# Mixer block: neighborhood attention, bidirectional gated linear attention, and squared-ReLU MLP

A Trainium2 kernel in Tile, and a series of changes to it. Each change is traced through the code, then its result is given.

The kernel normalises 1536 tokens (512 of sequence `P`, 1024 of `S`), transposes them into `u_hi` and `u_lo`, and projects them with TensorE matmuls on float32r high and low parts. `Ring` loads weights through raw slots on SP and splits them on ScalarE and VectorE into a few live slots, and `run_dense` interleaves these projections with a side generator: `norm_side`, then `gla_all`, then `na_all`. Intermediate results go through DRAM tiles such as `glak_d` and `nao_d`. A last phase with pool `p2` merges the two branches by sigmoid gates and runs the output projection, the MLP and the final norm in two groups of 768 tokens. Tile derives the waits from the accesses to each tile, and a slot passes to the next tile of its tag once all uses of the earlier one are over.

## The inputs

The reference program's inputs, by name, type and shape:

~~~text
x_prompt: float32 [1, 512, 1024]
x_sample: float32 [1, 1024, 1024]
norm_mix_g: float32 [1, 1024]
w_in: float32 [1, 1024, 5152]
b_in: float32 [1, 5152]
na_rpb: float32 [1, 8, 15, 31]
gk_fwd_w: float32 [1, 16, 256]
gk_fwd_b: float32 [1, 256]
gk_bwd_w: float32 [1, 16, 256]
gk_bwd_b: float32 [1, 256]
gla_norm_g: float32 [1, 128]
w_br_na: float32 [1, 512, 1024]
w_br_gla: float32 [1, 512, 1024]
w_out: float32 [1, 1024, 1024]
norm_mlp_g: float32 [1, 1024]
w_up: float32 [1, 1024, 4096]
w_down: float32 [1, 4096, 1024]
norm_final_g: float32 [1024]
~~~

## The kernel

This version passes the check below.

~~~python
from contextlib import ExitStack
import numpy as np
import concourse.bass as bass
import concourse.tile as tile
from concourse import mybir
from concourse._compat import with_exitstack
F32 = mybir.dt.float32
F32R = mybir.dt.float32r
I32 = mybir.dt.int32
AF = mybir.ActivationFunctionType
ALU = mybir.AluOpType
PSUM = bass.MemoryType.PSUM
DRAM = bass.MemoryType.DRAM
NT = 1536
EPS = 1e-6
NEG = -1.0e30
SEQ_OFF = {"P": 0, "S": 512}
SEQ_LEN = {"P": 512, "S": 1024}
GRP = [(0, 3), (1, 4), (3, 4), (5, 3)]
def view(ap, off, dims):
    return bass.AP(tensor=ap.tensor, offset=ap.offset + off, ap=[list(ap.ap[0])] + [list(d) for d in dims])
class Ring:
    def __init__(self, nc, raw, rawtag, nraw, pool, tag, nslots, items):
        self.nc, self.raw, self.pool, self.items = nc, raw, pool, items
        self.rawtag, self.tag, self.nraw, self.nslots = rawtag, tag, nraw, nslots
        self.loaded, self.parts = [], []
    def load(self):
        i = len(self.loaded)
        t = self.raw.tile([128, 1024], F32, tag=self.rawtag, bufs=self.nraw, name=f"{self.tag}r{i}")
        self.nc.sync.dma_start(t, self.items[i])
        self.loaded.append(t)
    def split(self):
        i = len(self.parts)
        t = self.loaded[i]
        hi = self.pool.tile([128, 1024], F32R, tag=self.tag + "h", bufs=self.nslots, name=f"{self.tag}h{i}")
        lo = self.pool.tile([128, 1024], F32R, tag=self.tag + "l", bufs=self.nslots, name=f"{self.tag}l{i}")
        self.nc.scalar.activation(hi, t, AF.Copy)
        self.nc.vector.tensor_tensor(lo, t, hi.bitcast(F32), op=ALU.subtract)
        self.parts.append((hi, lo))
    def fill(self, live):
        n = len(self.items)
        while True:
            if len(self.loaded) < n and len(self.loaded) - len(self.parts) < self.nraw:
                self.load()
            elif len(self.parts) < len(self.loaded) and len(self.parts) - live < self.nslots:
                self.split()
            else:
                return
    def get(self, i):
        return self.parts[i]
@with_exitstack
def tile_trunk(ctx: ExitStack, tc: tile.TileContext, d: dict, y: bass.AP):
    nc = tc.nc
    V, A, G, T, SP = nc.vector, nc.scalar, nc.gpsimd, nc.tensor, nc.sync
    dr = ctx.enter_context(tc.tile_pool(name="dr", bufs=1, space=DRAM))
    glaq_d = dr.tile([256, NT], F32, name="glaq_d")
    glak_d = dr.tile([256, NT], F32, name="glak_d")
    glav_d = dr.tile([NT, 512], F32, name="glav_d")
    glag_d = dr.tile([NT, 512], F32, name="glag_d")
    naq_d = dr.tile([512, NT], F32, name="naq_d")
    nak_d = dr.tile([512, NT], F32, name="nak_d")
    nav_d = dr.tile([12, 128, 512], F32, name="nav_d")
    gate_d = dr.tile([2048, NT], F32, name="gate_d")
    nao_d = dr.tile([512, NT], F32, name="nao_d")
    go_d = dr.tile([NT, 512], F32, name="go_d")
    cst = ctx.enter_context(tc.tile_pool(name="cst", bufs=1))
    raw = ctx.enter_context(tc.tile_pool(name="raw", bufs=1))
    rngp = ctx.enter_context(tc.tile_pool(name="rng", bufs=1))
    psp = ctx.enter_context(tc.tile_pool(name="psp", bufs=2, space=PSUM))
    uid = [0]
    def ps(tag):
        uid[0] += 1
        return psp.tile([128, 512], F32, tag=tag, name=f"ps{tag}{uid[0]}")
    ST = {"lr": 4, "q0": 0, "q1": 1, "k0": 2, "k1": 3}
    items, where = [], {}
    def add(name, *aps):
        where[name] = len(items)
        items.extend(aps)
    def add_mv(b):
        add(f"mv{b}", d["wmv"][2 * b], d["wmv"][2 * b + 1])
    for n in ("lr", "q0", "k0"):
        add(n, d["wst"][ST[n]])
    add_mv(0)
    add_mv(4)
    add("q1", d["wst"][1])
    add("k1", d["wst"][3])
    add_mv(1)
    add_mv(5)
    add_mv(2)
    add_mv(3)
    for i in range(8):
        add(f"na{i}", d["wst"][5 + i])
    for i in range(16):
        add(f"gate{i}", d["wst"][13 + i])
    for g in range(2):
        for i in range(8):
            add(f"br{g}.{i}", d["wbr"][i])
        for i in range(4):
            add(f"out{g}.{i}", d["wout"][2 * i], d["wout"][2 * i + 1])
        for i in range(32):
            add(f"up{g}.{i}", d["wup"][i])
    ring = Ring(nc, raw, "wraw", 2, rngp, "w", 3, items)
    def split_act(hi, lo, src):
        A.activation(hi, src, AF.Copy)
        V.tensor_tensor(lo, src, hi.bitcast(F32), op=ALU.subtract)
    ring.load()
    ident = cst.tile([128, 128], F32, name="ident")
    SP.dma_start(ident, d["ident"])
    nhalf = cst.tile([128, 4], F32, name="nhalf")
    V.memset(nhalf, -0.5)
    one = cst.tile([128, 1], F32, name="one")
    V.memset(one, 1.0)
    def rstd_of(ss, n):
        w = ss.shape[1]
        V.tensor_scalar(ss, ss, scalar1=1.0 / n, scalar2=EPS, op0=ALU.mult, op1=ALU.add)
        G.tensor_tensor(ss, ss, nhalf[:, :w], op=ALU.pow)
    def norm_tile(src, gb, pool, tag, bufs):
        uid[0] += 1
        xn = pool.tile([128, 1024], F32, tag=tag, bufs=bufs, name=f"xn{uid[0]}")
        ss = pool.tile([128, 1], F32, tag="ss", bufs=4, name=f"ss{uid[0]}")
        A.activation(xn, src, AF.Square, accum_out=ss)
        rstd_of(ss, 1024)
        V.scalar_tensor_tensor(out=xn, in0=src, scalar=ss, in1=gb, op0=ALU.mult, op1=ALU.mult)
        return xn
    def transp_tile(xn, hi, lo, tag):
        for half in range(2):
            pt = ps(tag)
            for k in range(4):
                T.transpose(pt[:, k * 128:(k + 1) * 128], xn[:, (half * 4 + k) * 128:(half * 4 + k + 1) * 128], ident)
            p3 = pt.rearrange("p (k t) -> p k t", k=4)
            h = hi[:, half * 4:half * 4 + 4]
            A.activation(h, p3, AF.Copy)
            V.tensor_tensor(lo[:, half * 4:half * 4 + 4], p3, h.bitcast(F32), op=ALU.subtract)
    ph1 = ExitStack()
    up_ = ph1.enter_context(tc.tile_pool(name="u", bufs=1))
    u_hi = {s: up_.tile([128, 8, SEQ_LEN[s]], F32R, name=f"uhi{s}") for s in "PS"}
    u_lo = {s: up_.tile([128, 8, SEQ_LEN[s]], F32R, name=f"ulo{s}") for s in "PS"}
    SEGS = [("P", 0), ("S", 0), ("S", 1)]
    bcol = up_.tile([128, 29], F32, name="bcol")
    gkb = up_.tile([128, 4], F32, name="gkb")
    stg = ph1.enter_context(tc.tile_pool(name="stg", bufs=2))
    def dense_cm(wname, seg, evac, last):
        s, si = SEGS[seg]
        wi = where[wname]
        def mm():
            if seg == 0:
                ring.fill(wi if last else where["lr"])
            hi, lo = ring.get(wi)
            p = ps("d")
            xh, xl = u_hi[s], u_lo[s]
            sl = slice(si * 512, si * 512 + 512)
            for k in range(8):
                wh, wl = hi[:, k * 128:(k + 1) * 128], lo[:, k * 128:(k + 1) * 128]
                T.matmul(p, wh, xh[:, k, sl], start=(k == 0), stop=False)
                T.matmul(p, wh, xl[:, k, sl], start=False, stop=False)
                T.matmul(p, wl, xh[:, k, sl], start=False, stop=(k == 7))
            return lambda: evac(p, seg)
        return mm
    def tok_ap(t, k, i):
        if i < 4:
            return t["P"][:, k, i * 128:(i + 1) * 128]
        return t["S"][:, k, (i - 4) * 128:(i - 3) * 128]
    brow = {}
    def dense_tm(b, i, evac):
        wi = where[f"mv{b}"]
        def mm():
            if i == 0:
                ring.fill(wi)
                brow[b] = stg2.tile([128, 256], F32, tag="brow", name=f"brow{b}")
                SP.dma_start(brow[b], d["brow"][b])
            p = ps("d")
            for half in range(2):
                if half and i == 11:
                    ring.fill(wi + 1)
                hi, lo = ring.get(wi + half)
                for kk in range(4):
                    k = half * 4 + kk
                    xh, xl = tok_ap(u_hi, k, i), tok_ap(u_lo, k, i)
                    wh, wl = hi[:, kk * 256:(kk + 1) * 256], lo[:, kk * 256:(kk + 1) * 256]
                    T.matmul(p[:, :256], xh, wh, start=(k == 0), stop=False)
                    T.matmul(p[:, :256], xh, wl, start=False, stop=False)
                    T.matmul(p[:, :256], xl, wh, start=False, stop=(k == 7))
            return lambda: evac(p, b, i)
        return mm
    def out_cm(dst, cb, row, scale=False):
        def evac(p, seg):
            uid[0] += 1
            t = stg.tile([128, 512], F32, tag="st", name=f"st{uid[0]}")
            if scale:
                A.activation(t, p, AF.Identity, bias=bq8[:, cb:cb + 1], scale=0.125)
            else:
                A.activation(t, p, AF.Identity, bias=bcol[:, cb:cb + 1])
            SP.dma_start(dst[row:row + 128, seg * 512:(seg + 1) * 512], t)
        return evac
    def out_tm(p, b, i):
        uid[0] += 1
        t = stg2.tile([128, 256], F32, tag="sv", name=f"sv{uid[0]}")
        V.tensor_tensor(t, p[:, :256], brow[b], op=ALU.add)
        c = (b % 2) * 256
        if b < 2:
            SP.dma_start(glav_d[i * 128:(i + 1) * 128, c:c + 256], t)
        elif b < 4:
            if i < 4:
                dst = nav_d[0:4].rearrange("i (h r c) e -> r (i h) c e", h=2, r=8)[2 * i:2 * i + 2]
            else:
                dst = nav_d[4:12].rearrange("g (r c) e -> r g c e", r=16)[2 * (i - 4):2 * (i - 4) + 2]
            for r in range(2):
                SP.dma_start(dst[r][:, :, c:c + 256], t[r * 64:r * 64 + 64])
        else:
            A.activation(t, t, AF.Silu)
            G.tensor_tensor(t, t, gng, op=ALU.mult)
            SP.dma_start(glag_d[i * 128:(i + 1) * 128, c:c + 256], t)
    pend = [None]
    def run_dense(units, side=None, rate=1.0):
        acc = 0.0
        for mm, cost in units:
            if pend[0] is not None:
                pend[0]()
                pend[0] = None
            acc += rate * cost
            while side is not None and acc >= 1.0:
                acc -= 1.0
                if next(side, 0) == 0:
                    side = None
            pend[0] = mm()
    def flush():
        if pend[0] is not None:
            pend[0]()
            pend[0] = None
    gla = ExitStack()
    stg2 = gla.enter_context(tc.tile_pool(name="stg2", bufs=2))
    glc = gla.enter_context(tc.tile_pool(name="glc", bufs=1))
    gkr = glc.tile([128, 512], F32R, name="gkr")
    lrs = glc.tile([128, NT], F32R, name="lrs")
    gng = glc.tile([128, 256], F32, name="gng")
    msk = glc.tile([128, 640], F32, name="msk")
    def evac_lr(p, seg):
        uid[0] += 1
        t = stg.tile([128, 512], F32, tag="st", name=f"lr{uid[0]}")
        A.activation(t, p, AF.Identity, bias=bcol[:, 4:5])
        h = lrs[:, seg * 512:(seg + 1) * 512]
        A.activation(h, t, AF.Copy)
        for r in (32, 96):
            V.tensor_tensor(h[r:r + 32], t[r:r + 32], h[r:r + 32].bitcast(F32), op=ALU.subtract)
    ph0 = ExitStack()
    p0 = ph0.enter_context(tc.tile_pool(name="p0", bufs=1))
    gb = p0.tile([128, 1024], F32, name="gmix")
    xt = {}
    def load_x(i):
        xt[i] = p0.tile([128, 1024], F32, tag="x", bufs=4, name=f"x{i}")
        SP.dma_start(xt[i], d["x"][i * 128:(i + 1) * 128])
    def norm_side():
        for i in range(4):
            load_x(i)
            if i == 0:
                SP.dma_start(gb, d["gmix"])
        SP.dma_start(bcol, d["bcol"])
        SP.dma_start(gkb, d["gkb"])
        gkw = p0.tile([128, 512], F32, name="gkw")
        SP.dma_start(gkw, d["gkw"])
        SP.dma_start(gng, d["gng"])
        SP.dma_start(msk, d["masks"])
        prev = None
        for i in range(13):
            if prev is not None:
                xn, j = prev
                s, o = ("P", j * 128) if j < 4 else ("S", (j - 4) * 128)
                transp_tile(xn, u_hi[s][:, :, o:o + 128], u_lo[s][:, :, o:o + 128], "a")
                prev = None
            if i < 12:
                prev = (norm_tile(xt[i], gb, p0, "xn", 2), i)
                if i + 4 < 12:
                    load_x(i + 4)
            if i == 1:
                A.activation(gkr, gkw, AF.Copy)
                V.tensor_tensor(gkr[64:128], gkw[64:128], gkr[64:128].bitcast(F32), op=ALU.subtract)
                V.tensor_scalar(bq8, bcol, scalar1=0.125, scalar2=None, op0=ALU.mult)
            yield 1
    bq8 = up_.tile([128, 29], F32, name="bq8")
    ns = norm_side()
    next(ns)
    ring.fill(0)
    for _ in range(4):
        next(ns)
    first = []
    for seg in range(3):
        first.append((dense_cm("lr", seg, evac_lr, False), 1.0))
        first.append((dense_cm("q0", seg, out_cm(glaq_d, 0, 0, True), False), 1.0))
        first.append((dense_cm("k0", seg, out_cm(glak_d, 2, 0), False), 1.0))
    run_dense(first, ns, 1.4)
    for _ in ns:
        pass
    ring.fill(where["q0"])
    run_dense([(dense_tm(0, i, out_tm), 0.5) for i in range(12)])
    flush()
    ph0.close()
    gl = gla.enter_context(tc.tile_pool(name="gl", bufs=1))
    def gla_side(s, pair):
        n = SEQ_LEN[s] // 128
        off = SEQ_OFF[s]
        nseg = n // 4
        u = f"{s}{pair}"
        v = gl.tile([128, 8, 256], F32, tag="v", name=f"v{u}")
        att = gl.tile([128, 2, 8, 128], F32, tag="att", name=f"att{u}")
        qd = gl.tile([128, 2, 8, 128], F32, tag="qd", name=f"qd{u}")
        st = gl.tile([128, 2, 8, 128], F32, tag="stt", name=f"stt{u}")
        cd = gl.tile([128, 2, 8], F32, tag="cd", name=f"cd{u}")
        G.memset(st[0:64, :, 0], 0.0)
        G.memset(st[64:128, :, n - 1], 0.0)
        for si in range(nseg):
            c0 = si * 4
            t0 = off + si * 512
            w = f"{u}{si}"
            q = gl.tile([128, 512], F32, tag="q", name=f"q{w}")
            k = gl.tile([128, 512], F32, tag="k", name=f"k{w}")
            SP.dma_start(q, glaq_d[pair * 128:(pair + 1) * 128, t0:t0 + 512])
            SP.dma_start(k, glak_d[pair * 128:(pair + 1) * 128, t0:t0 + 512])
            SP.dma_start(v[:, c0:c0 + 4], glav_d[t0:t0 + 512, pair * 256:(pair + 1) * 256].rearrange("(c p) e -> p c e", p=128))
            Y = gl.tile([128, 1024], F32, tag="Y", name=f"Y{w}")
            X = gl.tile([128, 1024], F32, tag="X", name=f"X{w}")
            G.memset(X, 1.0)
            def scores(qt, kt, res):
                for h in range(2):
                    p = ps("a")
                    hs = slice(h * 64, h * 64 + 64)
                    for c in range(4):
                        cs = slice(c * 128, c * 128 + 128)
                        T.matmul(p[:, cs], kt[hs, cs], qt[hs, cs], start=True, stop=True)
                    res.append(p)
            def ew(l):
                sz = 1 << (l - 1)
                nb = 512 // (2 * sz)
                dim = [[2 * sz, nb], [1, sz]]
                last = [[2 * sz, nb], [0, sz]]
                cat = [[512 + sz, 2]]
                hv = [[sz, 2]]
                qt = gl.tile([128, 512], F32, tag="Q", bufs=2, name=f"Q{w}{l}")
                V.tensor_tensor(view(qt, 0, hv + dim), view(q, 0, hv + dim), view(Y, 0, cat + dim), op=ALU.mult)
                kt = k
                if l > 1:
                    kt = gl.tile([128, 512], F32, tag="K", bufs=2, name=f"K{w}{l}")
                    V.tensor_tensor(view(kt, 0, hv + dim), view(k, 0, hv + dim), view(X, 0, cat + dim), op=ALU.mult)
                sfl, pbu = view(X, 0, dim), view(X, 512 + sz, dim)
                pful, sblf = view(Y, 512 + 2 * sz - 1, last), view(Y, 0, last)
                V.tensor_tensor(sfl, sfl, pful, op=ALU.mult)
                V.tensor_tensor(pbu, pbu, sblf, op=ALU.mult)
                yy = view(Y, 0, cat + dim)
                V.tensor_tensor(yy, yy, view(Y, sz, [[511, 2]] + last), op=ALU.mult)
                return qt, kt
            def merge(l, pp):
                for h in range(2):
                    dst = att[:, h, c0:c0 + 4]
                    src = pp[h].rearrange("p (c i) -> p c i", c=4)
                    if l == 0:
                        A.activation(dst, src, AF.Copy, scale=2.0)
                    elif l <= 5:
                        m = msk[:, (l - 1) * 128:l * 128].bitcast(I32).unsqueeze(1).broadcast_to([128, 4, 128])
                        V.copy_predicated(dst, m, src)
                    else:
                        sz = 1 << (l - 1)
                        for b in range(128 // sz):
                            js = slice(b * sz, b * sz + sz)
                            isl = slice((b ^ 1) * sz, (b ^ 1) * sz + sz)
                            A.activation(dst[js, :, isl], src[js, :, isl], AF.Copy)
            zp = []
            for dr_ in range(2):
                p = ps("b")
                T.matmul(p, gkr[:, (dr_ * 2 + pair) * 128:(dr_ * 2 + pair + 1) * 128], lrs[:, t0:t0 + 512], start=True, stop=True)
                zp.append(p)
            r0 = []
            scores(q, k, r0)
            yield 1
            merge(0, r0)
            nc.scalar.preload_act_table_set("natural_log_exp_and_others")
            tt = [gl.tile([128, 512], F32, tag=tg, bufs=2, name=f"z{tg}{w}") for tg in ("Q", "K")]
            dst = [Y[:, 512:], Y[:, :512]]
            bias = [gkb[:, dr_ * 2 + pair:dr_ * 2 + pair + 1] for dr_ in range(2)]
            for dr_ in range(2):
                A.activation(tt[dr_], zp[dr_], AF.Abs, bias=bias[dr_])
                V.tensor_scalar(dst[dr_], zp[dr_], scalar1=bias[dr_], scalar2=0.0, op0=ALU.add, op1=ALU.min)
            for dr_ in range(2):
                A.activation(tt[dr_], tt[dr_], AF.Exp, scale=-1.0)
            for dr_ in range(2):
                A.activation(tt[dr_], tt[dr_], AF.Ln, bias=one)
                V.tensor_tensor(dst[dr_], dst[dr_], tt[dr_], op=ALU.subtract)
            for dr_ in range(2):
                A.activation(dst[dr_], dst[dr_], AF.Exp, scale=1.0 / 16.0)
            yield 1
            nxt = ew(1)
            yield 1
            kd = None
            for l in range(1, 8):
                res = []
                scores(nxt[0], nxt[1], res)
                if l < 7:
                    nxt = ew(l + 1)
                else:
                    kd = [gl.tile([128, 512], F32, tag="K", bufs=2, name=f"kd{w}{h}") for h in range(2)]
                    for h in range(2):
                        hs = slice(h * 64, h * 64 + 64)
                        V.tensor_tensor(kd[h][0:64], k[hs], X[hs, :512], op=ALU.mult)
                        V.tensor_tensor(kd[h][64:128], k[hs], X[hs, 512:], op=ALU.mult)
                        q3 = q[hs].rearrange("p (c i) -> p c i", c=4)
                        V.tensor_tensor(qd[0:64, h, c0:c0 + 4], q3, Y[hs, 512:].rearrange("p (c i) -> p c i", c=4), op=ALU.mult)
                        V.tensor_tensor(qd[64:128, h, c0:c0 + 4], q3, Y[hs, :512].rearrange("p (c i) -> p c i", c=4), op=ALU.mult)
                        V.tensor_copy(cd[0:64, h, c0:c0 + 4], view(Y[hs], 512 + 127, [[128, 4]]))
                        V.tensor_copy(cd[64:128, h, c0:c0 + 4], view(Y[hs], 0, [[128, 4]]))
                merge(l, res)
                yield 1
            kt_ = []
            for h in range(2):
                p = ps("b")
                for c in range(4):
                    T.transpose(p[:, c * 128:(c + 1) * 128], kd[h][:, c * 128:(c + 1) * 128], ident)
                t = gl.tile([128, 512], F32, tag="Q", bufs=2, name=f"kdt{w}{h}")
                A.activation(t, p, AF.Copy)
                kt_.append(t)
            yield 1
            for h in range(2):
                p = ps("b")
                for c in range(4):
                    T.matmul(p[:, c * 128:(c + 1) * 128], kt_[h][:, c * 128:(c + 1) * 128], v[:, c0 + c, h * 128:(h + 1) * 128], start=True, stop=True)
                p3 = p.rearrange("p (c e) -> p c e", c=4)
                hi = min(n, c0 + 5)
                A.activation(st[0:64, h, c0 + 1:hi], p3[0:64, :hi - c0 - 1], AF.Copy)
                lo = max(0, c0 - 1)
                A.activation(st[64:128, h, lo:c0 + 3], p3[64:128, lo - c0 + 1:], AF.Copy)
            yield 1
        for c in range(1, n - 1):
            for h in range(2):
                e = n - 1 - c
                V.scalar_tensor_tensor(out=st[0:64, h, c + 1], in0=st[0:64, h, c], scalar=cd[0:64, h, c:c + 1], in1=st[0:64, h, c + 1], op0=ALU.mult, op1=ALU.add)
                V.scalar_tensor_tensor(out=st[64:128, h, e - 1], in0=st[64:128, h, e], scalar=cd[64:128, h, e:e + 1], in1=st[64:128, h, e - 1], op0=ALU.mult, op1=ALU.add)
        yield 1
        prev = None
        for c2 in range(n // 2 + 1):
            cur = None
            if c2 < n // 2:
                gt = gl.tile([128, 2, 256], F32, tag="gt", bufs=2, name=f"gt{u}{c2}")
                t0 = off + c2 * 256
                SP.dma_start(gt, glag_d[t0:t0 + 256, pair * 256:(pair + 1) * 256].rearrange("(c p) e -> p c e", p=128))
                p = ps("c")
                for cc in range(2):
                    c = c2 * 2 + cc
                    for h in range(2):
                        o = p[:, cc * 256 + h * 128:cc * 256 + h * 128 + 128]
                        T.matmul(o, att[:, h, c], v[:, c, h * 128:(h + 1) * 128], start=True, stop=False)
                        T.matmul(o, qd[:, h, c], st[:, h, c], start=False, stop=True)
                cur = (p, gt, t0)
            if prev is not None:
                p, gt, t0 = prev
                ss = gl.tile([128, 4], F32, tag="ss4", bufs=2, name=f"ss4{u}{c2}")
                jk = gl.tile([128, 128], F32, tag="jk", name=f"jk{u}{c2}")
                for e in range(4):
                    A.activation(jk, p[:, e * 128:(e + 1) * 128], AF.Square, accum_out=ss[:, e:e + 1])
                rstd_of(ss, 128)
                g2 = gt.rearrange("p c e -> p (c e)")
                for e in range(4):
                    es = slice(e * 128, e * 128 + 128)
                    V.scalar_tensor_tensor(out=g2[:, es], in0=p[:, es], scalar=ss[:, e:e + 1], in1=g2[:, es], op0=ALU.mult, op1=ALU.mult)
                SP.dma_start(go_d[t0:t0 + 256, pair * 256:(pair + 1) * 256].rearrange("(c p) e -> p c e", p=128), gt)
            prev = cur
            yield 1
    def gla_all():
        for pair in range(2):
            for s in "PS":
                yield from gla_side(s, pair)
    mid = []
    mid += [(dense_tm(4, i, out_tm), 0.5) for i in range(12)]
    for n_, dst, cb in (("q1", glaq_d, 1), ("k1", glak_d, 3)):
        mid += [(dense_cm(n_, seg, out_cm(dst, cb, 128, cb < 2), True), 1.0) for seg in range(3)]
    for b in (1, 5, 2, 3):
        mid += [(dense_tm(b, i, out_tm), 0.5) for i in range(12)]
    for i in range(8):
        dst = naq_d if i % 2 == 0 else nak_d
        mid += [(dense_cm(f"na{i}", seg, out_cm(dst, 5 + i, (i // 2) * 128, i % 2 == 0), True), 1.0) for seg in range(3)]
    gs = gla_all()
    run_dense(mid, gs, 1.6)
    for _ in gs:
        pass
    flush()
    gla.close()
    nae = ExitStack()
    na = nae.enter_context(tc.tile_pool(name="na", bufs=1))
    ks, qh, ql, vs, vraw = {}, {}, {}, {}, {}
    pt = {}
    for hf in range(2):
        for b in range(2):
            pt["S", hf, b] = na.tile([128, 4, 128], F32, name=f"ptS{hf}{b}")
            G.memset(pt["S", hf, b], 0.0)
    for j in range(4):
        pt["P", j] = na.tile([128, (4, 6, 6, 4)[j] * 64], F32, name=f"ptP{j}")
        G.memset(pt["P", j], 0.0)
    bcols = {"S": [0, 552, 1288, 2024, 2576], "P": [2576, 2768, 3024, 3280, 3472]}
    btile = {}
    def na_load(s, h):
        n, off = SEQ_LEN[s], SEQ_OFF[s]
        res = []
        for nm, src in (("k", nak_d), ("q", naq_d)):
            t = na.tile([128, 1024], F32, tag="qkraw", name=f"{nm}raw{s}{h}")
            for r in range(2):
                SP.dma_start(t[r * 64:r * 64 + 64, :n], src[h * 64:h * 64 + 64, off:off + n])
            res.append(t)
        if h % 2 == 0:
            i0, ni = (0, 4) if s == "P" else (4, 8)
            vraw[s] = na.tile([128, ni, 128], F32, tag=f"vraw{s}", name=f"vraw{s}{h}")
            SP.dma_start(vraw[s], nav_d[i0:i0 + ni, :, h * 64:h * 64 + 128].rearrange("i p e -> p i e"))
        bc = bcols[s]
        if s == "P":
            b = na.tile([128, 896], F32, tag="biasP", name=f"biasP{h}")
            SP.dma_start(b, d["nab"][h, :, bc[0]:bc[4]])
            for j in range(4):
                btile[s, j] = b[:, bc[j] - bc[0]:bc[j + 1] - bc[0]]
        else:
            for jj in range(2):
                b = na.tile([128, 1288], F32, tag=f"biasS{jj}", name=f"biasS{h}{jj}")
                SP.dma_start(b, d["nab"][h, :, bc[2 * jj]:bc[2 * jj + 2]])
                for j in (2 * jj, 2 * jj + 1):
                    btile[s, j] = b[:, bc[j] - bc[2 * jj]:bc[j + 1] - bc[2 * jj]]
        return res
    def na_prep(s, h, res):
        n = SEQ_LEN[s]
        rows = n // 64
        kt, qt = res
        ks[s] = na.tile([128, 8, rows, 8], F32R, tag=f"ks{s}", name=f"ks{s}{h}")
        k4 = kt[:, :n].rearrange("p (r g c) -> p g r c", r=rows, g=8, c=8)
        A.activation(ks[s], k4, AF.Copy)
        V.tensor_tensor(ks[s][64:128], k4[64:128], ks[s][64:128].bitcast(F32), op=ALU.subtract)
        qh[s] = na.tile([128, 4, rows, 16], F32R, tag=f"qh{s}", name=f"qh{s}{h}")
        ql[s] = na.tile([128, 4, rows, 16], F32R, tag=f"ql{s}", name=f"ql{s}{h}")
        q4 = qt[:, :n].rearrange("p (r j c) -> p j r c", r=rows, j=4, c=16)
        split_act(qh[s], ql[s], q4)
        ni = 4 if s == "P" else 8
        vs[s] = na.tile([128, ni, 128], F32R, tag=f"vs{s}", name=f"vs{s}{h}")
        vr = vraw[s][:, :, (h % 2) * 64:(h % 2) * 64 + 64]
        split_act(vs[s][:, :, 0:64], vs[s][:, :, 64:128], vr)
    def subs(s, it):
        if s == "S":
            g0, ng = GRP[it]
            out = []
            for hf in range(2):
                w, o = ((88, 0), (96, 32))[hf]
                tl = pt["S", hf, it % 2]
                out.append(dict(q=it * 256 + hf * 128, k=(g0, ng, o, w), win=tl[:, :ng, o:o + w],
                                bias=btile[s, it][:, hf * ng * 88:hf * ng * 88 + ng * w].rearrange("p (g w) -> p g w", g=ng),
                                tr=[(tl[:, g], g0 + g) for g in range(ng)]))
            return out
        out = []
        for j in (2 * it, 2 * it + 1):
            g0, ng = GRP[j]
            p0_ = g0 // 2
            tl = pt["P", j]
            npair = (2, 3, 3, 2)[j]
            o = (g0 - 2 * p0_) * 64
            out.append(dict(q=j * 128, k=(g0, ng, 0, 64), win=tl[:, o:o + ng * 64].rearrange("p (g w) -> p g w", g=ng),
                            bias=btile[s, j].rearrange("p (g w) -> p g w", g=ng),
                            tr=[(tl[:, g * 128:(g + 1) * 128], p0_ + g) for g in range(npair)]))
        return out
    class Item:
        pass
    def st_a(s, h, it):
        x = Item()
        x.s, x.h, x.it, x.u = s, h, it, f"{s}{h}{it}"
        x.ks, x.qh, x.ql, x.vs = ks[s], qh[s], ql[s], vs[s]
        x.subs = subs(s, it)
        qf = [t.rearrange("p j r c -> p (j r c)") for t in (x.qh, x.ql)]
        for b in x.subs:
            p = ps("a")
            g0, ng, o, w = b["k"]
            kk = x.ks.rearrange("p g r c -> p g (r c)")[:, g0:g0 + ng, o:o + w]
            pv = p[:, :ng * w].rearrange("p (g w) -> p g w", g=ng)
            T.matmul(pv, qf[0][:, b["q"]:b["q"] + 128], kk, start=True, stop=False)
            T.matmul(pv, qf[1][:, b["q"]:b["q"] + 128], kk, start=False, stop=True)
            b["p"] = pv
        return x
    def st_b(x):
        sm = na.tile([128, 4], F32, tag="sm", bufs=3, name=f"sm{x.u}")
        for i, b in enumerate(x.subs):
            m = sm[:, i:i + 1]
            V.tensor_tensor_reduce(out=b["win"], in0=b["p"], in1=b["bias"], op0=ALU.add, op1=ALU.max, scale=1.0, scalar=-3.0e38, accum_out=m)
            V.tensor_scalar(m, m, scalar1=-1.0, scalar2=None, op0=ALU.mult)
            A.activation(b["win"], b["win"], AF.Exp, bias=m, accum_out=sm[:, 2 + i:3 + i])
        V.reciprocal(sm[:, 2:4], sm[:, 2:4])
        for i, b in enumerate(x.subs):
            V.tensor_scalar(b["win"], b["win"], scalar1=sm[:, 2 + i:3 + i], scalar2=None, op0=ALU.mult)
    def st_c(x):
        x.ptr = []
        if x.s == "S":
            ng = len(x.subs[0]["tr"])
            seq = [(x.subs[hf]["tr"][g][0], x.subs[0]["tr"][g][1], hf) for g in range(ng) for hf in range(2)]
        else:
            seq = [(a, g, i) for i, b in enumerate(x.subs) for a, g in b["tr"]]
        hi = na.tile([128, 1024], F32R, tag="pth", name=f"pth{x.u}")
        lo = na.tile([128, 1024], F32R, tag="ptl", name=f"ptl{x.u}")
        for b0 in range(0, len(seq), 4):
            part = seq[b0:b0 + 4]
            p = ps("b")
            for e, (a, g, hf) in enumerate(part):
                T.transpose(p[:, e * 128:(e + 1) * 128], a, ident)
            wd = len(part) * 128
            sl = slice(b0 * 128, b0 * 128 + wd)
            A.activation(hi[:, sl], p[:, :wd], AF.Copy)
            V.tensor_tensor(lo[:, sl], p[:, :wd], hi[:, sl].bitcast(F32), op=ALU.subtract)
        x.hi, x.lo, x.seq = hi, lo, seq
    def st_d(x, oT):
        p = ps("c")
        if x.s == "S":
            mv = [(slice(i * 128, i * 128 + 256), x.seq[i][1], 0, 256) for i in range(0, len(x.seq), 2)]
        else:
            mv = [(slice(i * 128, i * 128 + 128), g, hf * 128, 128) for i, (a, g, hf) in enumerate(x.seq)]
        for i, (sl, g, o, wd) in enumerate(mv):
            for t in (x.hi, x.lo):
                T.matmul(p[:, o:o + wd], x.vs[:, g], t[:, sl], start=(i == 0 and t is x.hi), stop=(i == len(mv) - 1 and t is x.lo), skip_group_check=True)
        return p
    def st_e(x, p, oT):
        t = na.tile([64, 256], F32, tag="otmp", name=f"otmp{x.u}")
        A.activation(t, p[64:128, :256], AF.Copy)
        rows = SEQ_LEN[x.s] // 64
        if x.s == "S":
            o4 = oT.rearrange("p (r j c) -> p j r c", r=16, j=4, c=16)[:, x.it]
            V.tensor_tensor(o4, p[0:64, :256].rearrange("p (r c) -> p r c", r=16), t.rearrange("p (r c) -> p r c", r=16), op=ALU.add)
        else:
            o4 = oT[:, :512].rearrange("p (r j c) -> p j r c", r=8, j=4, c=16)[:, 2 * x.it:2 * x.it + 2]
            V.tensor_tensor(o4, p[0:64, :256].rearrange("p (j r c) -> p j r c", j=2, r=8), t.rearrange("p (j r c) -> p j r c", j=2, r=8), op=ALU.add)
    def na_all():
        work = []
        for h in range(8):
            work += [("S", h, it) for it in range(4)] + [("P", h, it) for it in range(2)]
        ld = {("S", 0): na_load("S", 0)}
        na_prep("S", 0, ld["S", 0])
        ld["P", 0] = na_load("P", 0)
        yield 1
        q1 = q2 = q3 = None
        oTt = na.tile([128, 1024], F32, name="oTt")
        oT = {"S": oTt[0:64], "P": oTt[64:128]}
        for i in range(len(work) + 3):
            if q3 is not None:
                st_e(q3[0], q3[1], oT[q3[0].s])
                x = q3[0]
                if x.it == (3 if x.s == "S" else 1):
                    n, off = SEQ_LEN[x.s], SEQ_OFF[x.s]
                    SP.dma_start(nao_d[x.h * 64:x.h * 64 + 64, off:off + n], oT[x.s][:, :n])
                q3 = None
            if q2 is not None:
                x = q2
                q3 = (x, st_d(x, None))
                q2 = None
            cur = None
            if i < len(work):
                s, h, it = work[i]
                cur = st_a(s, h, it)
            if q1 is not None:
                st_c(q1)
                q2 = q1
            q1 = cur
            if cur is not None:
                st_b(cur)
                if s == "S" and it == 1:
                    na_prep("P", h, ld["P", h])
                    if h < 7:
                        pass
                if s == "P" and it == 0 and h < 7:
                    ld["S", h + 1] = na_load("S", h + 1)
                if s == "P" and it == 1 and h < 7:
                    na_prep("S", h + 1, ld["S", h + 1])
                    ld["P", h + 1] = na_load("P", h + 1)
            yield 1
    gates = []
    for i in range(16):
        gates += [(dense_cm(f"gate{i}", seg, out_cm(gate_d, 13 + i, i * 128), True), 1.0) for seg in range(3)]
    nag = na_all()
    run_dense(gates, nag, 1.0)
    for _ in nag:
        pass
    flush()
    nae.close()
    ph1.close()
    p2 = ctx.enter_context(tc.tile_pool(name="p2", bufs=1))
    dn = Ring(nc, p2, "draw", 2, p2, "dn", 2, [d["wdn"][i] for _ in range(2) for i in range(32)])
    GT = 768
    for g in range(2):
        base = g * GT
        h_ = []
        for t in range(6):
            x = p2.tile([128, 1024], F32, tag=f"h{t}", name=f"h{g}{t}")
            SP.dma_start(x, d["x"][base + t * 128:base + (t + 1) * 128])
            h_.append(x)
        gm = p2.tile([128, 1024], F32, tag="gn", name=f"gmlp{g}")
        SP.dma_start(gm, d["gmlp"])
        def big(nm):
            return p2.tile([128, 8, GT], F32R, tag="act", bufs=4, name=f"{nm}{g}")
        xh, xl = big("xh"), big("xl")
        for kt in range(4):
            t = p2.tile([128, 1024], F32, tag="tmp", bufs=2, name=f"nao{g}{kt}")
            SP.dma_start(t[:, :GT], nao_d[kt * 128:(kt + 1) * 128, base:base + GT])
            split_act(xh[:, kt], xl[:, kt], t[:, :GT])
        for t in range(6):
            gt = p2.tile([128, 1024], F32, tag="tmp", bufs=2, name=f"go{g}{t}")
            SP.dma_start(gt[:, :512], go_d[base + t * 128:base + (t + 1) * 128])
            p = ps("b")
            for k in range(4):
                T.transpose(p[:, k * 128:(k + 1) * 128], gt[:, k * 128:(k + 1) * 128], ident)
            sl = slice(t * 128, (t + 1) * 128)
            split_act(xh[:, 4:8, sl], xl[:, 4:8, sl], p.rearrange("p (k t) -> p k t", k=4))
        mh, ml = big("mh"), big("ml")
        for i in range(8):
            wi = where[f"br{g}.{i}"]
            ring.fill(wi)
            sg = []
            for b in range(2):
                t = p2.tile([128, GT], F32, tag=("hdh", "hdl")[b], bufs=3, name=f"sg{g}{i}{b}")
                SP.dma_start(t, gate_d[b * 1024 + i * 128:b * 1024 + (i + 1) * 128, base:base + GT])
                A.activation(t, t, AF.Sigmoid)
                sg.append(t)
            wh, wl = ring.get(wi)
            for hf in range(2):
                sl = slice(hf * 384, hf * 384 + 384)
                for b in range(2):
                    p = ps("da"[b])
                    for k in range(4):
                        e = b * 4 + k
                        es = slice(e * 128, e * 128 + 128)
                        T.matmul(p[:, :384], wh[:, es], xh[:, e, sl], start=(k == 0), stop=False)
                        T.matmul(p[:, :384], wh[:, es], xl[:, e, sl], start=False, stop=False)
                        T.matmul(p[:, :384], wl[:, es], xh[:, e, sl], start=False, stop=(k == 3))
                    V.tensor_tensor(sg[b][:, sl], p[:, :384], sg[b][:, sl], op=ALU.mult)
                V.tensor_tensor(sg[0][:, sl], sg[0][:, sl], sg[1][:, sl], op=ALU.add)
                split_act(mh[:, i, sl], ml[:, i, sl], sg[0][:, sl])
        for b in range(4):
            wi = where[f"out{g}.{b}"]
            ring.fill(wi)
            for t in range(6):
                p = ps("d")
                sl = slice(t * 128, t * 128 + 128)
                for half in range(2):
                    if half and t == 5:
                        ring.fill(wi + 1)
                    wh, wl = ring.get(wi + half)
                    for kk in range(4):
                        k = half * 4 + kk
                        es = slice(kk * 256, kk * 256 + 256)
                        T.matmul(p[:, :256], mh[:, k, sl], wh[:, es], start=(k == 0), stop=False)
                        T.matmul(p[:, :256], mh[:, k, sl], wl[:, es], start=False, stop=False)
                        T.matmul(p[:, :256], ml[:, k, sl], wh[:, es], start=False, stop=(k == 7))
                hs = h_[t][:, b * 256:(b + 1) * 256]
                V.tensor_tensor(hs, p[:, :256], hs, op=ALU.add)
        ring.fill(where[f"up{g}.0"])
        x2h, x2l = big("x2h"), big("x2l")
        for t in range(6):
            xn = norm_tile(h_[t], gm, p2, "tmp", 2)
            sl = slice(t * 128, t * 128 + 128)
            transp_tile(xn, x2h[:, :, sl], x2l[:, :, sl], "b")
        hd = {}
        def up(f):
            wi = where[f"up{g}.{f}"]
            ring.fill(wi)
            wh, wl = ring.get(wi)
            hd[f] = [p2.tile([128, GT], F32R, tag=f"hd{c}", bufs=3, name=f"hd{c}{g}{f}") for c in "hl"]
            for hf in range(2):
                sl = slice(hf * 384, hf * 384 + 384)
                p = ps("d")
                for k in range(8):
                    es = slice(k * 128, k * 128 + 128)
                    T.matmul(p[:, :384], wh[:, es], x2h[:, k, sl], start=(k == 0), stop=False)
                    T.matmul(p[:, :384], wh[:, es], x2l[:, k, sl], start=False, stop=False)
                    T.matmul(p[:, :384], wl[:, es], x2h[:, k, sl], start=False, stop=(k == 7))
                r = p2.tile([128, 1024], F32, tag="tmp", bufs=2, name=f"rl{g}{f}{hf}")[:, :384]
                A.activation(r, p[:, :384], AF.Relu)
                V.tensor_tensor(r, r, r, op=ALU.mult)
                split_act(hd[f][0][:, sl], hd[f][1][:, sl], r)
        def down(f0):
            dn.fill(g * 32 + f0)
            for t in range(6):
                sl = slice(t * 128, t * 128 + 128)
                for c in range(2):
                    cs = slice(c * 512, c * 512 + 512)
                    p = ps("ac"[c])
                    for f in (f0, f0 + 1):
                        wh, wl = dn.get(g * 32 + f)
                        a, b = hd[f]
                        T.matmul(p, a[:, sl], wh[:, cs], start=(f == f0), stop=False)
                        T.matmul(p, a[:, sl], wl[:, cs], start=False, stop=False)
                        T.matmul(p, b[:, sl], wh[:, cs], start=False, stop=(f != f0))
                    V.tensor_tensor(h_[t][:, cs], p, h_[t][:, cs], op=ALU.add)
        up(0)
        for f in range(0, 32, 2):
            up(f + 1)
            if f + 2 < 32:
                up(f + 2)
            down(f)
        gf = p2.tile([128, 1024], F32, tag="gn", name=f"gfin{g}")
        SP.dma_start(gf, d["gfin"])
        for t in range(6):
            xn = norm_tile(h_[t], gf, p2, "tmp", 2)
            SP.dma_start(y[base + t * 128:base + (t + 1) * 128], xn)
def _layout(x_prompt, x_sample, norm_mix_g, w_in, b_in, na_rpb, gk_fwd_w, gk_fwd_b, gk_bwd_w, gk_bwd_b,
            gla_norm_g, w_br_na, w_br_gla, w_out, norm_mlp_g, w_up, w_down, norm_final_g):
    f = np.float32
    d = {}
    c = np.ascontiguousarray
    d["x"] = np.concatenate([np.asarray(x_prompt)[0], np.asarray(x_sample)[0]], 0)
    w, b = np.asarray(w_in)[0], np.asarray(b_in)[0]
    naq, nak, nav, gq, gk, gv, gg, lr, gates = 0, 512, 1024, 1536, 1792, 2048, 2560, 3072, 3104
    ar = np.arange(128)
    cols = [gq + ar, gq + 128 + ar, gk + ar, gk + 128 + ar, lr + np.tile(np.arange(32), 4)]
    for i in range(4):
        cols += [naq + i * 128 + ar, nak + i * 128 + ar]
    for i in range(16):
        cols += [gates + i * 128 + ar]
    def stat(m):
        return m.reshape(-1, 128, m.shape[1]).transpose(1, 0, 2).reshape(128, -1)
    d["wst"] = c(np.stack([stat(w[:, i]) for i in cols]))
    d["bcol"] = c(np.stack([b[i] for i in cols], 1))
    mv = [gv, gv + 256, nav, nav + 256, gg, gg + 256]
    d["wmv"] = c(np.stack([stat(w[h * 512:(h + 1) * 512, m:m + 256]) for m in mv for h in range(2)]))
    d["brow"] = c(np.stack([np.broadcast_to(b[m:m + 256], (128, 256)) for m in mv]))
    br = np.concatenate([np.asarray(w_br_na)[0], np.asarray(w_br_gla)[0]], 0)
    d["wbr"] = c(np.stack([stat(br[:, i * 128:(i + 1) * 128]) for i in range(8)]))
    wo = np.asarray(w_out)[0]
    d["wout"] = c(np.stack([stat(wo[h * 512:(h + 1) * 512, m * 256:(m + 1) * 256]) for m in range(4) for h in range(2)]))
    wu = np.asarray(w_up)[0]
    d["wup"] = c(np.stack([stat(wu[:, i * 128:(i + 1) * 128]) for i in range(32)]))
    d["wdn"] = c(np.asarray(w_down)[0].reshape(32, 128, 1024))
    gkm = np.zeros((32, 512), f)
    gkm[:16, :256] = np.asarray(gk_fwd_w)[0]
    gkm[16:, 256:] = np.asarray(gk_bwd_w)[0]
    d["gkw"] = c(np.tile(gkm, (4, 1)))
    gkb = np.concatenate([np.asarray(gk_fwd_b)[0], np.asarray(gk_bwd_b)[0]])
    d["gkb"] = c(gkb.reshape(4, 128).T)
    for n, a in (("gmix", np.asarray(norm_mix_g)[0]), ("gmlp", np.asarray(norm_mlp_g)[0]), ("gfin", np.asarray(norm_final_g))):
        d[n] = c(np.broadcast_to(a, (128, 1024)))
    d["gng"] = c(np.broadcast_to(np.tile(np.asarray(gla_norm_g)[0], 2), (128, 256)))
    d["ident"] = np.eye(128, dtype=f)
    m = np.zeros((128, 5, 128), f)
    jj, ii = np.meshgrid(ar, ar, indexing="ij")
    for l in range(5):
        m[:, l] = ((jj >> (l + 1)) == (ii >> (l + 1))) & ((jj >> l) != (ii >> l))
    d["masks"] = m.reshape(128, 640)
    d["nab"] = _na_bias(np.asarray(na_rpb)[0])
    return d
def _na_bias(rpb):
    tabs = []
    def tab(rows, qr0, j, kr0, nkr):
        g0, ng = GRP[j]
        q = np.arange(128)
        qr, qc = (qr0 + q // 16)[:, None], (16 * j + q % 16)[:, None]
        k = np.arange(ng * nkr * 8)
        kr = (kr0 + (k // 8) % nkr)[None]
        kc = ((g0 + k // (8 * nkr)) * 8 + k % 8)[None]
        rs = np.clip(qr - 4, 0, rows - 8)
        cs = np.clip(qc - 8, 0, 48)
        ok = (kr >= rs) & (kr < rs + 8) & (kc >= cs) & (kc < cs + 16)
        dr = np.clip(kr - qr + 7, 0, 14)
        dc = np.clip(kc - qc, -15, 15) + 15
        return np.where(ok[None], rpb[:, dr, dc], np.float32(NEG))
    for j in range(4):
        tabs.append(tab(16, 0, j, 0, 11))
        tabs.append(tab(16, 8, j, 4, 12))
    for j in range(4):
        tabs.append(tab(8, 0, j, 0, 8))
    return np.ascontiguousarray(np.concatenate(tabs, 2).astype(np.float32))
def kernel(**inputs):
    import concourse.bacc as _bacc
    from concourse.bass_utils import run_bass_kernel_spmd as _run
    nc = _bacc.Bacc("TRN2", target_bir_lowering=False, num_devices=1)
    data = _layout(**inputs)
    arrays, aps = {}, {}
    for name, a in data.items():
        a = np.ascontiguousarray(a)
        arrays[f"in_{name}_dram"] = a
        aps[name] = nc.dram_tensor(f"in_{name}_dram", a.shape, mybir.dt.from_np(a.dtype), kind="ExternalInput").ap()
    out = nc.dram_tensor("out_0_dram", (NT, 1024), F32, kind="ExternalOutput").ap()
    with tile.TileContext(nc) as tc:
        with tc.manual_schedule():
            tile_trunk(tc, aps, out)
    r = _run(nc, [arrays], core_ids=[0])
    yy = r.results[0]["out_0_dram"]
    return yy[:512].reshape(1, 512, 1024), yy[512:].reshape(1, 1024, 1024)
~~~

## The check

Each version is built for the chip and then run in the instruction-level simulator with its race detector on. The run must end, and the outputs must be finite and agree with the reference within bounds. A version can fail by a data race (a PSUM bank conflict among them), a semaphore race, a deadlock, NaN or inf, wrong values, a read of memory that it has not written, or a refusal by the build. The simulator fills memory that was never written with NaN and refuses most reads of bytes that still belong to an earlier tile. Tile gives a tile its slot at its first write; tiles of one tag take their slots in the order in which the code first writes them, while other ready work may be reordered; a deadlock over slots is found when the kernel is built.

## Change 1, to the kernel above

~~~diff
--- before.py
+++ after.py
@@ -166,7 +166,7 @@
         def mm():
             if i == 0:
                 ring.fill(wi)
-                brow[b] = stg2.tile([128, 256], F32, tag="brow", name=f"brow{b}")
+                brow[b] = stg.tile([128, 256], F32, tag="brow", name=f"brow{b}")
                 SP.dma_start(brow[b], d["brow"][b])
             p = ps("d")
             for half in range(2):
@@ -194,7 +194,7 @@
         return evac
     def out_tm(p, b, i):
         uid[0] += 1
-        t = stg2.tile([128, 256], F32, tag="sv", name=f"sv{uid[0]}")
+        t = stg.tile([128, 256], F32, tag="sv", name=f"sv{uid[0]}")
         V.tensor_tensor(t, p[:, :256], brow[b], op=ALU.add)
         c = (b % 2) * 256
         if b < 2:
@@ -228,7 +228,6 @@
             pend[0]()
             pend[0] = None
     gla = ExitStack()
-    stg2 = gla.enter_context(tc.tile_pool(name="stg2", bufs=2))
     glc = gla.enter_context(tc.tile_pool(name="glc", bufs=1))
     gkr = glc.tile([128, 512], F32R, name="gkr")
     lrs = glc.tile([128, NT], F32R, name="lrs")
@@ -643,6 +642,8 @@
                 q3 = None
             if q2 is not None:
                 x = q2
+                if x.it == 0:
+                    oT[x.s] = na.tile([64, SEQ_LEN[x.s]], F32, tag=f"oT{x.s}", name=f"oT{x.u}")
                 q3 = (x, st_d(x, None))
                 q2 = None
             cur = None
~~~

The change serves `brow` and `sv` from `stg`, drops `stg2`, and gives `na_all` a fresh 64-partition `oT` tile per head and sequence, leaving `oTt` declared. Two things are to be checked: whether every pool open during `na_all` fits together in SBUF, and whether `oT[x.s]` is rebound only after `st_e` and the `nao_d` store have finished with the previous head's tile.

During `na_all` the SBUF pools open beside `na` are `cst` (0.56 KiB per partition), `raw` (8), `rng` (24), `u` (96.28) and `stg`. `stg` has `bufs=2` and now three tags: `st` at 2 KiB, `brow` and `sv` at 1 KiB each, so 8 KiB. It belongs to `ph1`, which closes after `nae`. The sum is 136.84 KiB. The Trainium skill's SBUF page gives about 208 KiB usable, which leaves 71.16.

In `na`, `pt` takes 13 KiB, `qkraw` and `vraw` 10, the biases 13.56, `ks`, `qh`, `ql` and `vs` 24, `pth` and `ptl` 8, `otmp` and `sm` 1.09, `oTt` 4: 73.66 KiB. The `oT` tags add 4 and 2, because a 64-partition tile reserves its bytes on all partitions. The 79.66 KiB do not fit. The longer-lived staging and the `oT` tiles each overrun alone, and both meet in this one sum.

The rebinding itself is ordered. A step runs `st_e` and the store for item `i - 3` before rebinding for item `i - 2`, and an earlier head's last item of the same sequence lies at least three items back.

Verdict: the build refuses it.

Result: the version was refused by the build.

~~~text
ValueError: Not enough space for pool "na" with 79.65625 kb per partition, max_allocated=0 in MemoryType.SB. There was 71 kb per partition left
  Pool allocated at kernel.py:483
  line 876, in kernel: tile_trunk(tc, aps, out)
~~~

## Change 2, to the kernel above

~~~diff
--- before.py
+++ after.py
@@ -300,7 +300,7 @@
         off = SEQ_OFF[s]
         nseg = n // 4
         u = f"{s}{pair}"
-        v = gl.tile([128, 8, 256], F32, tag="v", name=f"v{u}")
+        v = gl.tile([128, n, 256], F32, tag="v", name=f"v{u}", padded=None) if False else gl.tile([128, 8, 256], F32, tag="v", name=f"v{u}")
         att = gl.tile([128, 2, 8, 128], F32, tag="att", name=f"att{u}")
         qd = gl.tile([128, 2, 8, 128], F32, tag="qd", name=f"qd{u}")
         st = gl.tile([128, 2, 8, 128], F32, tag="stt", name=f"stt{u}")
@@ -436,7 +436,7 @@
         for c2 in range(n // 2 + 1):
             cur = None
             if c2 < n // 2:
-                gt = gl.tile([128, 2, 256], F32, tag="gt", bufs=2, name=f"gt{u}{c2}")
+                gt = gl.tile([128, 2, 256], F32, tag="gt", name=f"gt{u}{c2}")
                 t0 = off + c2 * 256
                 SP.dma_start(gt, glag_d[t0:t0 + 256, pair * 256:(pair + 1) * 256].rearrange("(c p) e -> p c e", p=128))
                 p = ps("c")
@@ -676,7 +676,7 @@
     nae.close()
     ph1.close()
     p2 = ctx.enter_context(tc.tile_pool(name="p2", bufs=1))
-    dn = Ring(nc, p2, "draw", 2, p2, "dn", 2, [d["wdn"][i] for _ in range(2) for i in range(32)])
+    dn = Ring(nc, raw, "wraw", 2, p2, "dn", 2, [d["wdn"][i] for _ in range(2) for i in range(32)])
     GT = 768
     for g in range(2):
         base = g * GT
@@ -708,7 +708,7 @@
             ring.fill(wi)
             sg = []
             for b in range(2):
-                t = p2.tile([128, GT], F32, tag=("hdh", "hdl")[b], bufs=3, name=f"sg{g}{i}{b}")
+                t = p2.tile([128, GT], F32, tag=f"sg{b}", name=f"sg{g}{i}{b}")
                 SP.dma_start(t, gate_d[b * 1024 + i * 128:b * 1024 + (i + 1) * 128, base:base + GT])
                 A.activation(t, t, AF.Sigmoid)
                 sg.append(t)
~~~

The change gives `gt` the pool's default slot count, loads `dn` through the `raw` pool's `wraw` tag, moves `sg` to its own tags, and rewrites the `v` allocation as a conditional. Two things are to be checked: whether each `gt` can get its slot given when the previous one is stored to `go_d`, and whether `ring` and `dn` can always progress sharing two `wraw` slots.

Pool `gl` is opened with `bufs=1`, so tag `gt` has one slot. For `P`, `n` is 4 and `c2` runs over 0, 1, 2. Pass 0 loads the first `gt`. Pass 1 puts the load of the second from `glag_d` ahead of the `if prev is not None:` block, whose `go_d` store is the last use of the first. Both DMAs are issued from SP, in code order under `tc.manual_schedule()`. By the Trainium skill's DMA page, a DMA's waits are made on the issuing sequencer before dispatch. The load waits for the one slot, the slot waits for the store, and the store stands behind the load. VectorE then stops at the second `gt` in pass 2, so the first `S` segment's readers of `X` never run.

`ring.fill` in `up(2)` returns with two unsplit raw tiles, which hold both `wraw` slots. `dn.fill` in `down(0)` needs another, and its split precedes the ring's next split on ScalarE, a strict FIFO. That is a second circle, but `gla_side` comes earlier and SP stops there first.

Verdict: it deadlocks.

Result: the version deadlocked.

~~~text
DeadlockException: Deadlock detected!
Tile gtP01_1744 (needed by I-1745, InstDMACopy from kernel.py::441) is waiting for a slot of tag 'gt' of pool 'gl' (bufs=1); all of that tag's slots are held by gtP00_1705.
Tile XS01_2454 (needed by I-2455, InstMemset from kernel.py::321) is waiting for a slot of tag 'X' of pool 'gl' (bufs=1); all of that tag's slots are held by XS00_1828.
If the tiles on a line above must be live at the same time, raise bufs= for their tag or give some of them another tag.
  line 873, in kernel: with tile.TileContext(nc) as tc:
~~~

## Change 3, to the kernel above

~~~diff
--- before.py
+++ after.py
@@ -78,9 +78,9 @@
         items.extend(aps)
     def add_mv(b):
         add(f"mv{b}", d["wmv"][2 * b], d["wmv"][2 * b + 1])
+    add_mv(0)
     for n in ("lr", "q0", "k0"):
         add(n, d["wst"][ST[n]])
-    add_mv(0)
     add_mv(4)
     add("q1", d["wst"][1])
     add("k1", d["wst"][3])
@@ -103,9 +103,7 @@
     def split_act(hi, lo, src):
         A.activation(hi, src, AF.Copy)
         V.tensor_tensor(lo, src, hi.bitcast(F32), op=ALU.subtract)
-    ring.load()
     ident = cst.tile([128, 128], F32, name="ident")
-    SP.dma_start(ident, d["ident"])
     nhalf = cst.tile([128, 4], F32, name="nhalf")
     V.memset(nhalf, -0.5)
     one = cst.tile([128, 1], F32, name="one")
@@ -139,12 +137,12 @@
     bcol = up_.tile([128, 29], F32, name="bcol")
     gkb = up_.tile([128, 4], F32, name="gkb")
     stg = ph1.enter_context(tc.tile_pool(name="stg", bufs=2))
-    def dense_cm(wname, seg, evac, last):
+    def dense_cm(wname, seg, evac):
         s, si = SEGS[seg]
         wi = where[wname]
         def mm():
             if seg == 0:
-                ring.fill(wi if last else where["lr"])
+                ring.fill(wi)
             hi, lo = ring.get(wi)
             p = ps("d")
             xh, xl = u_hi[s], u_lo[s]
@@ -164,8 +162,9 @@
     def dense_tm(b, i, evac):
         wi = where[f"mv{b}"]
         def mm():
+            if i == (4 if b == 0 else 0):
+                ring.fill(wi)
             if i == 0:
-                ring.fill(wi)
                 brow[b] = stg2.tile([128, 256], F32, tag="brow", name=f"brow{b}")
                 SP.dma_start(brow[b], d["brow"][b])
             p = ps("d")
@@ -250,50 +249,53 @@
         xt[i] = p0.tile([128, 1024], F32, tag="x", bufs=4, name=f"x{i}")
         SP.dma_start(xt[i], d["x"][i * 128:(i + 1) * 128])
     def norm_side():
-        for i in range(4):
-            load_x(i)
-            if i == 0:
-                SP.dma_start(gb, d["gmix"])
+        load_x(0)
+        SP.dma_start(ident, d["ident"])
+        SP.dma_start(gb, d["gmix"])
+        load_x(1)
+        ring.load()
+        load_x(2)
+        ring.load()
+        load_x(3)
         SP.dma_start(bcol, d["bcol"])
         SP.dma_start(gkb, d["gkb"])
         gkw = p0.tile([128, 512], F32, name="gkw")
-        SP.dma_start(gkw, d["gkw"])
-        SP.dma_start(gng, d["gng"])
-        SP.dma_start(msk, d["masks"])
-        prev = None
-        for i in range(13):
-            if prev is not None:
-                xn, j = prev
-                s, o = ("P", j * 128) if j < 4 else ("S", (j - 4) * 128)
-                transp_tile(xn, u_hi[s][:, :, o:o + 128], u_lo[s][:, :, o:o + 128], "a")
-                prev = None
-            if i < 12:
-                prev = (norm_tile(xt[i], gb, p0, "xn", 2), i)
-                if i + 4 < 12:
-                    load_x(i + 4)
-            if i == 1:
+        xn = {}
+        for i in range(-2, 12):
+            if i == 0:
+                ring.split()
+                ring.split()
+            if i + 2 < 12:
+                xn[i + 2] = norm_tile(xt[i + 2], gb, p0, "xn", 3)
+                if i + 6 < 12:
+                    load_x(i + 6)
+            if i >= 0:
+                s, o = ("P", i * 128) if i < 4 else ("S", (i - 4) * 128)
+                transp_tile(xn.pop(i), u_hi[s][:, :, o:o + 128], u_lo[s][:, :, o:o + 128], "a")
+            if i == 4:
+                SP.dma_start(gkw, d["gkw"])
+                SP.dma_start(gng, d["gng"])
+                SP.dma_start(msk, d["masks"])
+            if i == 8:
                 A.activation(gkr, gkw, AF.Copy)
                 V.tensor_tensor(gkr[64:128], gkw[64:128], gkr[64:128].bitcast(F32), op=ALU.subtract)
                 V.tensor_scalar(bq8, bcol, scalar1=0.125, scalar2=None, op0=ALU.mult)
-            yield 1
+            if i >= 0:
+                yield 1
     bq8 = up_.tile([128, 29], F32, name="bq8")
     ns = norm_side()
     next(ns)
-    ring.fill(0)
-    for _ in range(4):
-        next(ns)
+    run_dense([(dense_tm(0, i, out_tm), 1.0) for i in range(12)], ns, 1.0)
+    for _ in ns:
+        pass
+    ph0.close()
     first = []
     for seg in range(3):
-        first.append((dense_cm("lr", seg, evac_lr, False), 1.0))
-        first.append((dense_cm("q0", seg, out_cm(glaq_d, 0, 0, True), False), 1.0))
-        first.append((dense_cm("k0", seg, out_cm(glak_d, 2, 0), False), 1.0))
-    run_dense(first, ns, 1.4)
-    for _ in ns:
-        pass
-    ring.fill(where["q0"])
-    run_dense([(dense_tm(0, i, out_tm), 0.5) for i in range(12)])
-    flush()
-    ph0.close()
+        first.append((dense_cm("lr", seg, evac_lr), 1.0))
+    for seg in range(3):
+        first.append((dense_cm("q0", seg, out_cm(glaq_d, 0, 0, True)), 1.0))
+    k0 = [(dense_cm("k0", seg, out_cm(glak_d, 2, 0)), 1.0) for seg in range(3)]
+    run_dense(first + k0[:1])
     gl = gla.enter_context(tc.tile_pool(name="gl", bufs=1))
     def gla_side(s, pair):
         n = SEQ_LEN[s] // 128
@@ -465,15 +467,15 @@
         for pair in range(2):
             for s in "PS":
                 yield from gla_side(s, pair)
-    mid = []
+    mid = k0[1:]
     mid += [(dense_tm(4, i, out_tm), 0.5) for i in range(12)]
     for n_, dst, cb in (("q1", glaq_d, 1), ("k1", glak_d, 3)):
-        mid += [(dense_cm(n_, seg, out_cm(dst, cb, 128, cb < 2), True), 1.0) for seg in range(3)]
+        mid += [(dense_cm(n_, seg, out_cm(dst, cb, 128, cb < 2)), 1.0) for seg in range(3)]
     for b in (1, 5, 2, 3):
         mid += [(dense_tm(b, i, out_tm), 0.5) for i in range(12)]
     for i in range(8):
         dst = naq_d if i % 2 == 0 else nak_d
-        mid += [(dense_cm(f"na{i}", seg, out_cm(dst, 5 + i, (i // 2) * 128, i % 2 == 0), True), 1.0) for seg in range(3)]
+        mid += [(dense_cm(f"na{i}", seg, out_cm(dst, 5 + i, (i // 2) * 128, i % 2 == 0)), 1.0) for seg in range(3)]
     gs = gla_all()
     run_dense(mid, gs, 1.6)
     for _ in gs:
@@ -667,7 +669,7 @@
             yield 1
     gates = []
     for i in range(16):
-        gates += [(dense_cm(f"gate{i}", seg, out_cm(gate_d, 13 + i, i * 128), True), 1.0) for seg in range(3)]
+        gates += [(dense_cm(f"gate{i}", seg, out_cm(gate_d, 13 + i, i * 128)), 1.0) for seg in range(3)]
     nag = na_all()
     run_dense(gates, nag, 1.0)
     for _ in nag:
@@ -782,6 +784,7 @@
                         T.matmul(p, a[:, sl], wl[:, cs], start=False, stop=False)
                         T.matmul(p, b[:, sl], wh[:, cs], start=False, stop=(f != f0))
                     V.tensor_tensor(h_[t][:, cs], p, h_[t][:, cs], op=ALU.add)
+            dn.fill(g * 32 + f0 + 2)
         up(0)
         for f in range(0, 32, 2):
             up(f + 1)
~~~

The change puts `mv0` first in the weight order, runs `dense_tm(0, i)` alongside a re-pipelined `norm_side`, moves two `k0` segments into `mid`, and refills `dn` after each `down`. Two things are to be checked: whether `dense_tm(0, i)` finds its `u_hi`/`u_lo` columns and ring parts already written, and whether each `glak_d` segment is stored before `gla_side` loads it.

Ring items 0 and 1 are `mv0`. `norm_side` loads both, splits both at `i == 0`, and first yields after `transp_tile` has written token tile 0. At rate 1.0 and cost 1.0, `run_dense` advances it one step before each `mm`, so `dense_tm(0, i)` follows the transposes of tile `i + 1`, or of all twelve for the last. `tok_ap` reads only tile `i`. `xn` has three slots for tiles `i` to `i + 2`. The fill at `i == 4` splits only item 2, into the third ring slot; item 3 is split at `i == 11` after item 0's last matmul, and item 4 in `lr`'s fill after item 1's.

`k0` segment 0 is stored by the first `pend[0]()` of `mid`, before the side's first step loads `glak_d`. Segments 1 and 2 are stored when the side has taken 1 and 3 steps. `S` starts only after `P`'s 16 yields, and Tile makes its loads wait for those stores.

The new `dn.fill` follows the loop holding every matmul on parts `f0` and `f0 + 1`, whose two slots it takes.

Verdict: it passes the check.

Result: the version passed the check.

## Change 4, to the kernel above

~~~diff
--- before.py
+++ after.py
@@ -764,7 +764,7 @@
                     T.matmul(p[:, :384], wh[:, es], x2h[:, k, sl], start=(k == 0), stop=False)
                     T.matmul(p[:, :384], wh[:, es], x2l[:, k, sl], start=False, stop=False)
                     T.matmul(p[:, :384], wl[:, es], x2h[:, k, sl], start=False, stop=(k == 7))
-                r = p2.tile([128, 1024], F32, tag="tmp", bufs=2, name=f"rl{g}{f}{hf}")[:, :384]
+                r = p2.tile([128, 384], F32, tag="rl", bufs=2, name=f"rl{g}{f}{hf}")
                 A.activation(r, p[:, :384], AF.Relu)
                 V.tensor_tensor(r, r, r, op=ALU.mult)
                 split_act(hd[f][0][:, sl], hd[f][1][:, sl], r)
~~~

The change allocates `r` in `up` as a 384-column tile under its own tag `rl` with two slots, instead of slicing a `tmp` tile. Two things are to be checked: whether `p2` with the `rl` slots fits in SBUF beside `cst`, `raw` and `rng`, and whether each `rl` slot is reused only after `split_act` has read the earlier `r`.

`p2` is entered on `ctx`, as are `cst`, `raw` and `rng`, so all four are open together. Per partition `cst` takes 0.56 KiB, `raw` two `wraw` slots of 4, and `rng` three slots each of `wh` and `wl`, 24: 32.56 KiB. In `p2`, `h0` to `h5` take 24 KiB, `gn` 4, the four `act` slots 24 each or 96, `tmp` 8, `hdh` and `hdl` 18, `draw` 8, `dnh` and `dnl` 16, and `ss` 0.13. That is 174.13 KiB.

`tmp` keeps both its 4 KiB slots, because `norm_tile` and the `nao` and `go` tiles still use it. Tag `rl` adds two slots of 384 float32, 3 KiB, so `p2` needs 177.13. With the 32.56 already placed the total is 209.69 KiB, and the Trainium skill's SBUF page gives about 208 KiB usable. The pool does not fit.

Reuse of `rl` is ordered. The last uses of `r` are the two reads in `split_act`, and Tile's release of a slot depends on all accessors, so the third `AF.Relu` waits for the first `r` to be read.

Verdict: the build refuses it.

Result: the version was refused by the build.

~~~text
ValueError: Not enough space for pool "p2" with 177.125 kb per partition, max_allocated=0 in MemoryType.SB. There was 175.28125 kb per partition left
  Pool allocated at kernel.py:678
  line 875, in kernel: tile_trunk(tc, aps, out)
~~~
